# A change to a kernel

A Trainium2 kernel in Tile. Each change is traced through the code before it is run; then its result is given, and at the end why.

## The inputs

From the reference program:

~~~python
D_MODEL = 2048
BATCH = 1
SEQ = 256
DEPTH = 1
CHUNK = 64
LEFT_CHUNKS = 8
BAND = (LEFT_CHUNKS + 1) * CHUNK
MEM_LEN = 256
A_HEADS = 16
A_HEAD_DIM = 64
A_WIDTH = A_HEADS * A_HEAD_DIM
MAX_REL = 128
B_HEADS = 16
QK_NOPE = 128
QK_ROPE = 64
V_HEAD = 128
Q_LORA = 512
KV_LORA = 512
ROPE_THETA = 10000.0
B_WIDTH = B_HEADS * V_HEAD
Q_BLOCK = 128
X_HEADS = 4
X_HEAD_DIM = D_MODEL // X_HEADS
D_FF = 5504
N_BRANCH = 2
IN_SPLITS = (A_WIDTH, 2 * A_WIDTH, 3 * A_WIDTH, 3 * A_WIDTH + Q_LORA,
             3 * A_WIDTH + Q_LORA + KV_LORA + QK_ROPE)
IN_COLS = 3 * A_WIDTH + Q_LORA + KV_LORA + QK_ROPE + N_BRANCH * D_MODEL
ALPHA = (2.0 * DEPTH) ** 0.25
BETA = (8.0 * DEPTH) ** -0.25
LN_EPS = 1e-5
RMS_EPS = 1e-6
NEG_INF = -1e30
kernel_name = 'hybrid_chunked_mla_macaron_deepnorm'
~~~

The reference program's inputs, by name, type and shape:

~~~text
x: float32 [1, 256, 2048]
mem: float32 [1, 256, 2048]
ffn1_w_in: float32 [1, 2048, 11008]
ffn1_w_out: float32 [1, 5504, 2048]
ln_ffn1_g: float32 [1, 2048]
ln_ffn1_b: float32 [1, 2048]
w_in: float32 [1, 2048, 8256]
gate_bias: float32 [1, 4096]
rel_bias: float32 [1, 16, 257]
q_a_norm: float32 [1, 512]
w_q_b: float32 [1, 512, 3072]
kv_a_norm: float32 [1, 512]
w_kv_b: float32 [1, 512, 4096]
w_o_a: float32 [1, 1024, 2048]
w_o_b: float32 [1, 2048, 2048]
w_out: float32 [1, 2048, 2048]
ln_mix_g: float32 [1, 2048]
ln_mix_b: float32 [1, 2048]
mem_ln_g: float32 [1, 2048]
mem_ln_b: float32 [1, 2048]
w_xq: float32 [1, 2048, 2048]
w_xkv: float32 [1, 2048, 4096]
w_xo: float32 [1, 2048, 2048]
ln_x_g: float32 [1, 2048]
ln_x_b: float32 [1, 2048]
ffn2_w_in: float32 [1, 2048, 11008]
ffn2_w_out: float32 [1, 5504, 2048]
ln_ffn2_g: float32 [1, 2048]
ln_ffn2_b: float32 [1, 2048]
~~~

## The kernel

This version passes the check below. Parts that the changes do not touch are left out, as marked.

~~~python
import math
from contextlib import ExitStack, nullcontext
import concourse.bass as bass
import concourse.tile as tile
from concourse import mybir
from concourse.masks import make_identity
from concourse._compat import with_exitstack
F32 = mybir.dt.float32
F32R = mybir.dt.float32r
I32 = mybir.dt.int32
U16 = mybir.dt.uint16
AF = mybir.ActivationFunctionType
ALU = mybir.AluOpType
AX = mybir.AxisListType
PSUM = bass.MemoryType.PSUM
P = 128
S = 256
D = 2048
KT = D // P
D_FF = 5504
NF = D_FF // P
NG = D_FF // 512
F_SPLIT = (24, 19)
SUMS_IN = {2: ("X0", 0), 4: ("X0", 1), 6: None}
AT_FIRST = 4, 6
SUMS_OUT = ({3: ("X1", 0), 5: ("X1", 1), 7: ("X0", 0), 9: ("X0", 1)},
            {3: ("X1", 0), 5: ("X1", 1), 7: ("X0", 0)})
SUMS_GATE, AT_GATE = {**SUMS_IN, 5: ("F", 0)}, ((2, 4, 5, 6), (2, 4, 5, 6), (2, 4, 6), (2, 4, 6))
ORDER_GATE = (0, 2, 1, 4, 5, 3, 6, 7)
# ... lines 30 to 39 stand in the diff
X_HEADS, X_DIM = 4, 512
LORA = 512
MAX_REL = 128
ALPHA = 2.0 ** 0.25
LN_EPS = 1e-5
RMS_EPS = 1e-6
NEG = -1e30
MAGIC = 0x5F3759DF
UNITS = 2
SOON, NEAR, LATE = 400, 100, -400
WARM = 9
HEADS = ("H4", "H5", "X2", "X3")
KEYS = ("X0", "X1", "X2", "X3")
VALUES = ("T0", "T1", "T2", "X0")
QUERIES = ("T2", "T2", "X0", "X1")
PASSES = ((0, 0), (0, 1), (1, 0))
VEC = {}
_n = 0
for _name, _w in (
    ("ln_ffn1_g", KT), ("ln_ffn1_b", KT), ("ln_mix_g", KT), ("ln_mix_b", KT),
    ("mem_ln_g", KT), ("mem_ln_b", KT), ("ln_x_g", KT), ("ln_x_b", KT),
    ("q_a_norm", 4), ("kv_a_norm", 4),
):
    VEC[_name] = (_n, _w)
    _n += _w
N_VEC = _n
GB = ["ln_ffn1", "ln_mix", "ln_x", "ln_ffn2"]
class Act:
    def __init__(self, blocks):
        self.blocks = blocks
    def both(self, kt):
        return self.blocks[kt // 4][:, kt % 4, :, :].rearrange("p a s -> p (a s)")
    def at(self, half, kt):
        return self.blocks[kt // 4][:, kt % 4, half, :]
    def blk(self, half, kt0, n):
        assert kt0 // 4 == (kt0 + n - 1) // 4
        return self.blocks[kt0 // 4][:, kt0 % 4:kt0 % 4 + n, half, :]
class Sums:
    def __init__(self, ap, tags, stage=None):
        self.ap, self.m, self.tags, self.stage = ap, ap.shape[1] // 4, tags, stage
class Kernel:
    def __init__(self, ctx, tc, t, out):
        self.tc, self.nc, self.t, self.out = tc, tc.nc, t, out
        def pool(name, bufs=1, **kw):
            return ctx.enter_context(tc.tile_pool(name=name, bufs=bufs, **kw))
        self.const = pool("const")
        self.wraw = pool("wraw", 3)
        self.whi = pool("whi", UNITS)
        self.wlo = pool("wlo", UNITS)
        self.blocks = pool("blocks")
        self.res = pool("res")
        self.work = pool("work", 4)
        self.small = pool("small", 4)
        self.ps_mm = pool("ps_mm", 4, space=PSUM)
        self.ps_at = pool("ps_at", 4, space=PSUM)
        self.items = []
        self.uid = 0
        self.chain = self.sent = self.last_hi = self.ln_act = None
        self.cut = self.early = False
    def name(self, s):
        self.uid += 1
        return f"{s}_{self.uid}"
    def block(self, tag, shape=(P, 8, S), dt=F32):
        return self.blocks.tile(list(shape), dt, tag=tag, name=self.name(tag))
    def act(self, tags):
        return Act([self.block(g, (P, 4, 2, S), F32R) for g in tags])
# ... lines 106 to 110 left out
        return self.small.tile([P, n], dt, tag=tag, name=self.name(tag), **({"bufs": bufs} if bufs else {}))
# ... lines 112 to 114 left out
        return self.ps_at.tile([P, 512], F32, tag="at", name=self.name("at"))
# ... lines 116 to 126 left out
    def weave(self, main, side, prio=SOON):
        for i in range(len(main) + 1):
            for f in side.get(i, ()):
# ... lines 130 to 132 left out
    def run(self):
        queue = [w if isinstance(w, (tuple, Sums)) else (w, None) for _, ws, _, _ in self.items for w in ws]
        ready, nxt, live = [], 0, 0
# ... lines 136 to 149 left out
        def load(i):
# ... lines 151 to 176 left out
        for fn, ws, held, prio in self.items:
            need = done + len(ws)
            while nxt < len(queue) and ahead(need, held):
                live += slots(queue[nxt])
                ready.append(load(nxt))
                highs.append(self.last_hi)
                nxt += 1
            got = [ready.pop(0) for _ in ws]
# ... lines 185 to 209 left out
    def mm_wide(self, ps, w, x, kts=range(KT), c=0):
        n = len(kts)
        hi, lo = ([v[:, c + j * P:c + (j + 1) * P] for j in range(n)] for v in w)
        for j, kt in enumerate(kts):
            self.nc.tensor.matmul(ps, hi[j], x.both(kt), start=(j == 0), stop=False)
# ... lines 215 to 345 left out
    def ln_steps(self, ln, st, x):
        def steps(tt):
# ... lines 348 to 350 left out
            def quarters(qs):
                def fn():
                    if tt == 0 and qs[0] == 0:
                        x["T"] = self.act(["T0", "T1", "T2", "T3"])
# ... lines 355 to 358 left out
    def gb_apply(self, i, h, qs=range(4)):
        nc = self.nc
        for q in qs:
            cs = slice(q * 512, (q + 1) * 512)
            g, b = self.w2(), self.w2()
            nc.gpsimd.dma_start(g, self.t["gb"][i, 0:1, cs].to_broadcast([P, 512]))
            nc.gpsimd.dma_start(b, self.t["gb"][i, 1:2, cs].to_broadcast([P, 512]))
# ... lines 366 to 386 left out
    def start(self):
        nc, t = self.nc, self.t
        xT = self.act(["T0", "T1", "T2", "T3"])
# ... lines 390 to 393 left out
        xr = self.block("H0", (P, KT // 2, S)), self.block("H1", (P, KT // 2, S))
        v = [xr[k // 4][:, k % 4 * 2:k % 4 * 2 + 2, :] for k in range(KT // 2)]
# ... lines 396 to 399 left out
        for k in range(KT // 2):
            raw = self.raw_tile()
            src = t["ffn1_w_in"][0, :, k * 2048:(k + 1) * 2048]
            n = (512, 1024, 2048)[min(k, 2)]
            for c in range(0, 2048, n):
                nc.sync.dma_start(raw[:, c:c + n], src[:, c:c + n])
            if k + 1 < KT // 2:
                x_load(nc.sync, k + 1)
            for i in range(0, 2, 1 if k == 0 else 2):
                m = 1 if k == 0 else 2
                hi, lo = (xT.blk(a, 2 * k + i, m) for a in (0, 1))
                if k == 0:
                    nc.vector.tensor_copy(hi, v[k][:, i:i + m, :])
                    nc.vector.tensor_tensor(lo, v[k][:, i:i + m, :], hi.bitcast(F32), ALU.subtract)
                else:
                    self.split(v[k], hi, lo)
            if k in AT_FIRST:
                if not qs:
                    qs.update((a, self.group_tile(1)) for a in range(4))
                self.forms_step(fx, SUMS_IN, k, lambda: xT, False)()
                t4 = self.weight_sums(raw, 512, self.block("H5", (P, 2048)))
                w = self.halves(raw[:, 512:], *self.unit()), self.halves(
                    t4, *(self.block(g, (P, 2048), F32R) for g in SUM_HOME[0]))
                self.mm_sums(ps, qs, w, 512, xT, fx[k], 2 * k, k == AT_FIRST[0], k == AT_FIRST[-1])
                continue
            w = self.unit()
            for c in range(0, 2048, 512 if k == 0 else 1024):
                d = c + (512 if k == 0 else 1024)
                self.split(raw[:, c:d], w[0][:, c:d], w[1][:, c:d])
            self.mm_pair(ps, w, 512, xT, (2 * k, 2 * k + 1), k == 0, k == KT // 2 - 1)
        return xT, (ps, qs, fx)
    def load_rest(self):
        nc, t = self.nc, self.t
        with self.tc.issue_after(self.last_load.ins):
            for tt in range(2):
                nc.sync.dma_start(self.h[tt], t["x"][tt])
            nc.sync.dma_start(self.vecs, t["vecs"])
    def rotation(self):
        r = self.w2((P, 2, S))
        self.nc.gpsimd.dma_start(r, self.t["rope"])
        return r
    def raw_tile(self):
        return self.wraw.tile([P, 2048], F32, tag="raw", name=self.name("raw"))
    def unit(self):
        return (self.whi.tile([P, 2048], F32R, tag="hi", name=self.name("hi")),
                self.wlo.tile([P, 2048], F32R, tag="lo", name=self.name("lo")))
    def ffn(self, tag, xT, st, first=None, steps=None, late=None, before=None, tags=None):
        t = self.t
        f0 = bank = 0
        turn = None
        fx = {}
        for half, nf in enumerate(F_SPLIT):
            hid, fh, homes = Act([]), {}, SUMS_OUT[half]
            end = half == len(F_SPLIT) - 1
            form = lambda c, fh=fh, homes=homes, hid=hid: self.forms_step(fh, homes, c, lambda: hid)
            for g in range(-(-nf // 4)):
                j, n = f0 // 4 + g, min(4, nf - 4 * g)
                qs, ps = {}, {}
                if j == 2 and first is not None:
                    self.add(self.load_rest)
                if j == 0 and first is not None:
                    main, (ps, qs, fx) = [], first
                    self.add(lambda qs=qs: self.shared(qs, 512), prio=SOON)
                elif j == 0 and before:
                    main = self.collect(self.first_group, tag, xT, before, ps, fx)
                else:
                    src = t[tag + "_w_in"][j] if n == 4 else t[tag + "_w_in_r"][0]
                    main = self.collect(self.pair_group, bank, src, n * P, KT, xT, SUMS_IN, fx, ps, qs, None, SUM_HOME + ("H5",))
                if turn and n < 4:
                    turn[5] = turn.pop(6)
                self.weave(main, turn or {}, prio=0)
                for c, (home, _) in homes.items():
                    if home == "X1" and c // 2 == g - 1:
                        self.add(form(c))
                hidden, turn = self.hidden(ps, bank, g, n, hid, qs)
                self.add(hidden, prio=SOON)
                if before and 2 <= j < 6:
                    self.add(lambda q=j - 2: self.gb_apply(2, self.h, (q,)), prio=LATE)
                if j == 0 and first is not None:
                    for c in set(SUMS_IN) - set(AT_FIRST):
                        self.add(self.forms_step(fx, SUMS_IN, c, xT, False))
                bank ^= 1
            if end and late:
                self.add(lambda: setattr(self, "cut", True))
            def out(hid=hid):
                x = lambda: hid
                src = [t[tag + "_w_out"][g, :, f0 * 1024:(f0 + nf) * 1024] for g in range(2)]
                self.out_pair(bank, src[0], 0, nf, x, homes, fh, half == 0, st if end else None,
                              SUM_HOME + ("H5",) if end else SUM_HOME)
                if end:
                    self.out_proj(tag + "_w_out_r", nf, x, False, st, steps, tags, 2, cut=tags is None)
                else:
                    self.out_pair(bank ^ 1, src[1], 1, nf, x, homes, fh, half == 0, None)
            main = self.collect(out)
            side = dict(turn)
            if end and late:
                side[len(main) - 6] = [late]
            for c, (home, k) in homes.items():
                if home == "X0":
                    side[4 + 2 * k] = side.get(4 + 2 * k, []) + [form(c)]
            if not end:
                for i in range(2):
                    side[len(main) - 3 + i] = [self.forms_step(fx, SUMS_IN, tuple(SUMS_IN)[i], xT)]
            self.weave(main, side, prio=0)
            turn = None
            f0 += nf
    def out_pair(self, bank, src, g, nk, x, at, fx, scale, st, sums_in=SUM_HOME):
        nc, h = self.nc, self.h
        ps, qs = {}, {}
        def shared():
            for (tt, a), s in qs["add"].items():
                c = (2 * g + a) * 512
                hs = h[tt][:, c:c + 512]
                if scale:
                    nc.vector.scalar_tensor_tensor(hs, hs, ALPHA, s, ALU.mult, ALU.add)
                else:
                    nc.vector.tensor_tensor(hs, hs, s, ALU.add)
        def finish():
            for tt in range(2):
                for a in range(2):
                    self.finish(tt, 2 * g + a, ps[tt, a], scale and not at, st)
        self.pair_group(bank, src, 512, nk, x, at, fx, ps, qs, shared, sums_in)
        self.add(finish)
    def group_tile(self, j):
        return self.at_tile() if j % 2 else self.mm_tile()
    def group_tiles(self, j):
        return {(tt, g): self.group_tile(j) for tt in range(2) for g in range(2)}
    def pair_group(self, bank, src, n, nk, x, at, fx, ps, qs, then=None, sums_in=SUM_HOME, order=None):
        order = range(-(-nk // 2)) if order is None else order
        sums = [c for c in order if c in at]
        for i, c in enumerate(order):
            kts = range(2 * c, min(2 * c + 2, nk))
            ap = src[:, kts[0] * 2 * n:(kts[-1] + 1) * 2 * n]
            if c in at:
                close = i + 1 < len(order) and order[i + 1] in at
                def fn(w, c=c, close=close):
                    if c == sums[0]:
                        qs.update((a, self.group_tile(bank + 1)) for a in range(4))
                    self.mm_sums(ps, qs, w, n, x(), fx[c], 2 * c, c == sums[0], c == sums[-1], close)
# ... lines 539 to 560 left out
    def first_group(self, tag, xT, before, ps, fx):
        t = self.t
        kept = {}
        def part(tt, g, tags=None, held=0, keep=False, again=False):
            def fn(w=None):
                if keep:
                    kept[g] = w
                w = kept.pop(g) if again else w
# ... lines 569 to 585 left out
    def hidden(self, ps, j, g, n, hid, qs):
# ... lines 587 to 602 left out
        def send():
            for tt in range(2):
                self.send(s[tt], u[tt], n * P)
        def turn():
            hid.blocks += self.act([f"H{g}"]).blocks
            for tt in range(2):
                self.join(s[tt], u[tt], n * P)
                hi, lo = (hid.blk(a, 4 * g, n)[:, :, tt * P:(tt + 1) * P] for a in (0, 1))
                self.split(u[tt].rearrange("p (i q) -> p i q", i=n), hi, lo)
        return product, {2: [send], 6: [turn]}
# ... lines 613 to 623 left out
    def out_proj(self, wname, nk, x, scale, st, steps=None, tags=None, n0=0, other=False, cut=False):
# ... lines 625 to 630 left out
        def part(n, tts, i, ps, tags=None, held=0, keep=False, again=False):
            grp = groups[i]
            def fn(w=None):
                if keep:
                    kept[i] = w
                w = kept.pop(i) if again else w
# ... lines 637 to 668 left out
        held = [sum(g is None for g in tags[:j]) for j in range(5)]
# ... lines 670 to 695 left out
    def send(self, s, u, n):
        return self.nc.sync.dma_start_transpose(self.words(s, n).rearrange("p (b q) -> p b q", q=P), self.words(u, n))
    def join(self, s, u, n, behind=None):
        with self.tc.issue_after((behind or self.next_hi).ins):
            self.nc.scalar.copy(self.words(u, n).rearrange("p (c k) -> p k c", k=2),
                                self.words(s, n).rearrange("p (k c) -> p k c", k=2))
# ... lines 702 to 712 left out
    def mixer(self, xT, st, steps):
# ... lines 714 to 717 left out
        def val(n, tts, g, ps, tags=None, held=0, keep=False, again=False):
            def fn(w=None):
                if keep:
                    kept[g] = w
                w = kept.pop(g) if again else w
# ... lines 723 to 735 left out
        first = self.collect(lambda: self.skewed(
            lambda tt, g, **kw: val(0, (tt,), g, ps, **kw), (),
# ... lines 738 to 741 left out
        second = self.collect(lambda: [val(1, (0, 1), g, ps1) for g in range(4)])
# ... lines 743 to 748 left out
        def gate(n):
# ... lines 750 to 760 left out
            self.pair_group(n % 2, t["w_gate"][n], 512, KT, xT, AT_GATE[n], fx, ps, qs, None, SUM_HOME + ("H5",),
# ... lines 762 to 789 left out
        def lat_send(k):
            def fn():
                for tt in range(2):
                    with self.tc.issue_after(self.last_load.ins):
                        self.sent = self.send(self.lat[:, tt, k, :], self.lu[:, k, tt, :], 512)
            return fn
        def lat_join(k):
            def fn():
                if k == 0:
                    self.c = self.act(["X0", "X2"])
                for tt in range(2):
                    self.join(self.lat[:, tt, k, :], self.lu[:, k, tt, :], 512)
# ... lines 802 to 808 left out
        self.pair_group(0, t["w_lat"][0], 512, KT, xT, SUMS_IN, fx, lps, lqs, None, SUM_HOME + ("H5",))
# ... lines 810 to 814 left out
        def kpe(w):
            both = w[0].rearrange("p (k m) -> p k m", k=KT)
            with self.prio(SOON):
                nc.scalar.copy(both[:, :, 64:], w[1].rearrange("p (k m) -> p k m", k=KT)[:, :, 64:].bitcast(F32))
            rope = self.rotation()
            ps = self.at_tile()
            for kt in range(KT):
                nc.tensor.matmul(ps, both[:, kt, :], xT().both(kt), start=(kt == 0), stop=(kt == KT - 1))
# ... lines 823 to 836 left out
        def a_proj(i, side=((), ())):
# ... lines 838 to 843 left out
            for k in range(2):
                self.add(one(k), t["w_qk"][i, k])
                for f in side[k]:
                    self.add(f)
        def scores(parts, spans_q):
            ps = self.at_tile()
            for c0, tt, nk in spans_q:
                for j, (q, k) in enumerate(parts):
                    nc.tensor.matmul(ps[:, c0:c0 + nk], q[:, tt * P:(tt + 1) * P], k[:, :nk],
                                     start=(j == 0), stop=(j == len(parts) - 1))
            return ps
# ... lines 855 to 864 left out
        def a_scores(i):
            def fn():
                load_rel(i + 1)
                for j in range(2):
                    bias = rel["t"][:, i % 2, j, :]
                    rows = slice(64 * j, 64 * j + 64)
                    ps = scores([(qk[i, 0][rows], qk[i, 1][rows])], CAUSAL)
# ... lines 872 to 881 left out
        def a_send(i):
            def fn():
                for j in range(2):
                    with self.tc.issue_after(self.last_load.ins):
                        self.sent = self.send(sc[i, j], pt[i, j], 3 * P)
            return fn
        def a_join(i):
            return lambda: [self.join(sc.pop((i, j)), pt[i, j], 3 * P, rot_hi[0] if rot_hi else None) for j in range(2)]
        def a_trans(i):
            def fn():
                for j in range(2):
                    pt[i, j] = self.transpose_p(sc.pop((i, j)), (0, P, 2 * P))
# ... lines 894 to 897 left out
        def a_out(i):
            def fn():
# ... lines 900 to 904 left out
                for j in range(2):
                    c = (2 * i + j) * A_DIM
                    pv(ps[64 * j:64 * j + 64], lambda kt: va["t"][:, kt, c:c + A_DIM], pt.pop((i, j)))
# ... lines 908 to 944 left out
        def b_proj(h):
# ... lines 946 to 954 left out
            def fn(w=None):
                if h % 2 == 0:
                    kept[h + 1] = w
                else:
                    w = kept.pop(h)
# ... lines 960 to 965 left out
        def b_scores(h, held):
            def fn():
                ps = scores([(bq.pop((h, 0)), bq.pop((h, 1))),
# ... lines 969 to 984 left out
        def b_send(h):
            def fn():
                with self.tc.issue_after(self.last_load.ins):
                    self.sent = self.send(bsc[h], bpt[h], 3 * P)
            return fn
        def b_join(h):
            return lambda: self.join(bsc.pop(h), bpt[h], 3 * P, bexp[min(h + 2, B_HEADS - 1)])
        def b_out(h):
            def fn():
                if h == 0:
                    oB["t"] = Act([])
                if h % 4 == 0:
                    oB["t"].blocks += self.act([("T2", "T3", "H4", "T1")[h // 4]]).blocks
                ps = self.at_tile()
                pv(ps, lambda kt: bv["t"][:, h // 4 % 2, kt, h % 4 * P:h % 4 * P + P], bpt.pop(h))
                self.split(ps[:, :S], oB["t"].at(0, h), oB["t"].at(1, h))
            return fn
        for i in range(NA):
            side = [[lat_send(0)], [], [lat_join(0)], [lat_join(1)]][2 * i:2 * i + 2] if i < 2 else ([], [])
            if i == 0:
                side[1].append(lat_send(1))
            if i > 1:
                side[0].extend(f(i - 2) for f in (a_send, a_join))
                side[1].append(a_out(i - 2))
            if i + 1 < NA:
                a_proj(i + 1, side)
            else:
                self.items += rope_items[:2]
                for f in side[0]:
                    self.add(f)
                self.items += rope_items[2:]
                for f in side[1]:
# ... lines 1017 to 1058 left out
        def out_b(g):
# ... lines 1060 to 1070 left out
            def send(n):
                def fn():
                    for tt in range(2):
                        v = gates[2 * g + n][:, tt]
                        with self.tc.issue_after(self.last_load.ins):
                            self.sent = self.send(v[:, 1, :], v[:, 0, :], 512)
                return fn
            def turn(n):
                def fn():
                    mix.blocks += self.act([("X0", "X1", "T0", "X3")[2 * g + n]]).blocks
                    for tt in range(2):
                        v = gates[2 * g + n][:, tt]
                        self.join(v[:, 1, :], v[:, 0, :], 512)
# ... lines 1084 to 1086 left out
            self.pair_group(g, t["w_o_b"][g], 512, KT, lambda: oB["t"], AT_YB[g], fb, ps, qs, None,
                            (("H5", "X2"), "X3"))
            self.add(done, prio=SOON)
            if g:
                return {1: [send(0)], 3: [turn(0), send(1)], 5: [turn(1)]}
            return {2: [send(0)], 4: [send(1)], 5: [turn(0)], 6: [turn(1)]}
        main = self.collect(lambda: out_a(0))
        self.weave(main, ends, prio=0)
        out_a(1)
        for c in (2, 4, 6):
            self.add(self.forms_step(fb, SUMS_YB, c, lambda: oB["t"]))
        side = out_b(0)
        last = {}
        main = self.collect(lambda: last.update(out_b(1)))
        self.weave(main, side, prio=0)
        def out():
            for g in range(2):
                self.out_pair(g, t["w_out"][g], g, KT, lambda: mix, (), None, True, st)
        side = self.mem_norm()
        for i, fs in last.items():
            side.setdefault(i, []).extend(fs)
        self.weave(self.collect(out), side, prio=0)
    def mem_norm(self):
        nc, t = self.nc, self.t
        e = self.mem = {}
        def load():
            e["m"] = [self.block(f"T{1 + tt}", (P, D)) for tt in range(2)]
            e["raw"] = [self.block(g) for g in ("T3", "H4")]
            for j in range(2):
                nc.gpsimd.dma_start(e["m"][j], t["mem"][j])
            for j in range(2):
                nc.gpsimd.dma_start(e["raw"][j], t["memT"][:, 8 * j:8 * j + 8, :])
        def stat(tt):
            def fn():
                if tt == 0:
                    e["diag"] = self.w2((P, 4, P))
                    e["ones"] = self.w1((P, P))
                    nc.gpsimd.memset(e["ones"], 1.0)
                st = self.ln_begin()
                with self.tc.issue_after(self.last_lo.ins):
                    for n in range(4):
                        self.ln_piece(st, e["m"][tt], n)
                kept = self.chain
                mean, r, _ = self.ln_scale(st)
                self.chain = kept
                for k, v in enumerate((mean, r)):
                    nc.vector.tensor_scalar(e["diag"][:, 2 * k + tt, :], self.ident, v, None, ALU.mult)
                if tt:
                    e["mT"] = self.act(["H0", "H1", "H2", "H3"])
            return fn
        def spread():
            ps = self.at_tile()
            with self.tc.issue_after(self.last_mm.ins):
                for j in range(4):
                    nc.tensor.matmul(ps[:, j * P:(j + 1) * P], e["ones"], e["diag"][:, j, :], start=True, stop=True)
            e["mr"] = self.w2((P, 2, 1, S))
            nc.scalar.copy(e["mr"].rearrange("p a o s -> p (a o s)"), ps)
        def quarter(q):
            def fn():
                v = e["raw"][q // 2][:, q % 2 * 4:q % 2 * 4 + 4, :]
                for k, op in enumerate((ALU.subtract, ALU.mult)):
                    nc.vector.tensor_tensor(v, v, e["mr"][:, k].to_broadcast([P, 4, S]), op)
                for j in range(4):
                    kt = 4 * q + j
                    nc.scalar.activation(v[:, j, :], v[:, j, :], AF.Identity,
                                         bias=self.vec("mem_ln_b", kt), scale=self.vec("mem_ln_g", kt))
                self.split(v, e["mT"].blk(0, 4 * q, 4), e["mT"].blk(1, 4 * q, 4))
            return fn
        return {0: [load], 2: [stat(0)], 6: [stat(1)], 8: [spread], 9: [quarter(0)], 11: [quarter(1)], 13: [quarter(2)], 14: [quarter(3)]}
    def turned_norm(self, ln, st, x):
        nc, e, got = self.nc, {}, {}
        def scale(tt):
            def fn():
                if tt == 0:
                    x["T"] = self.act(["T0", "T1", "T2", "T3"])
                got[tt] = self.ln_scale(st[tt])
            return fn
        def planes(tt, q):
            def fn():
                if tt == 0:
                    e[q] = self.block(("X2", "X3", "H5", "H4")[q], (P, 2, 2, 512))
                mean, r, nb = got[tt]
                hs = self.h[tt][:, q * 512:(q + 1) * 512]
                nc.vector.tensor_scalar(hs, hs, mean, r, ALU.subtract, ALU.mult)
                with self.tc.issue_after(self.next_hi.ins):
                    self.planes(hs, e[q][:, tt, 0, :], 512)
            return fn
        def send(tt, q):
            def fn():
                v = e[q][:, tt]
                with self.tc.issue_after(self.last_load.ins):
                    self.sent = self.send(v[:, 1, :], v[:, 0, :], 512)
            return fn
        def join(tt, q):
            def fn():
                v = e[q][:, tt]
                self.join(v[:, 1, :], v[:, 0, :], 512)
                f, a = (v[:, i, :].rearrange("p (j c) -> p j c", j=4) for i in range(2))
                for j in range(4):
                    kt = 4 * q + j
                    g, b = self.vec(ln + "_g", kt), self.vec(ln + "_b", kt)
                    if j % 2 == 0:
                        nc.scalar.activation(a[:, j], f[:, j], AF.Identity, bias=b, scale=g)
                    else:
                        nc.vector.tensor_scalar(a[:, j], f[:, j], g, b, ALU.mult, ALU.add)
                self.split(a, *(x["T"].blk(s, 4 * q, 4)[:, :, tt * P:(tt + 1) * P] for s in (0, 1)))
            return fn
        return scale, planes, send, join
    def cross(self, xT, st, norm, steps_out):
        nc, t, e = self.nc, self.t, self.mem
        q, k, v, sc, pt, o, turned = {}, {}, {}, {}, {}, {}, {}
        fq, fv, fx = {}, {}, {}
        m, x = lambda: e["mT"], lambda: o["t"]
        def key(j):
            def fn(w):
                if j == 0:
                    k["t"] = Act([])
                if j % 4 == 0:
                    k["t"].blocks += self.act([KEYS[j // 4]]).blocks
                ps = self.at_tile() if j in (6, 7, 8, 9, 10) else self.mm_tile()
                self.mm_wide(ps, w, m())
                self.split(self.total(ps), k["t"].at(0, j), k["t"].at(1, j))
            self.add(fn, t["w_xk"][j])
        def query(g):
            ps, qs = {}, {}
            def done():
                turned[g] = self.block(("H4", "H5")[g], (P, 2, 2, 512))
                for tt in range(2):
                    for a in range(2):
                        p = qs["add"][tt, a]
                        nc.vector.tensor_tensor(p, p, ps[tt, a], ALU.add)
                        self.planes(p, turned[g][:, a, tt, :], 512)
            def send(tt):
                def fn():
                    for a in range(2):
                        with self.tc.issue_after(self.last_load.ins):
                            self.sent = self.send(qs["add"][tt, a], turned[g][:, a, tt, :], 512)
                return fn
            def join(tt):
                return lambda: [self.join(qs["add"][tt, a], turned[g][:, a, tt, :], 512) for a in range(2)]
            self.pair_group(g, t["w_xq"][g], 512, KT, xT, AT_XQ[g], fq, ps, qs, None,
                            SUM_HOME)
            self.add(done, prio=SOON)
            return {1: [send(0)], 3: [send(1)], 4: [join(0)], 6: [join(1)]}
        def ready(h):
            def fn():
                q[h] = self.act([QUERIES[h]])
                for tt in range(2):
                    with self.tc.issue_after(self.next_hi.ins):
                        self.split(turned[h // 2][:, h % 2, tt, :].rearrange("p (j c) -> p j c", j=4),
                                   *(q[h].blk(a, 0, 4)[:, :, tt * P:(tt + 1) * P] for a in (0, 1)))
            return fn
        def val(g):
# ... lines 1240 to 1248 left out
            self.pair_group(0, t["w_xv"][g], 512, KT, m, AT_XV[g], fv, ps, qs, None,
                            (("T0", "T1"),) if g else SUM_HOME + ("T2",))
            self.add(done, prio=SOON)
        def scores(h):
            def fn():
                ps = self.at_tile()
                for tt in range(2):
                    for j in range(4):
                        for i, (a, b) in enumerate(PASSES):
                            nc.tensor.matmul(ps[:, tt * S:(tt + 1) * S], q[h].at(a, j)[:, tt * P:(tt + 1) * P],
                                             k["t"].at(b, 4 * h + j), start=(j + i == 0), stop=(j == 3 and i == 2))
                sc[h] = self.w2()
                with self.prio(NEAR):
                    self.softmax(sc[h], ((0, S), (S, 2 * S)), src=ps,
                                 scale=float(1.0 / math.sqrt(X_DIM)))
                if h == 2:
                    pt["u"] = self.block("T2", (P, 2, 512))
                pt[h] = self.w2() if h < 2 else pt["u"][:, h - 2, :]
                self.planes(sc[h], pt[h], 512)
            return fn
        def send(h):
            def fn():
                with self.tc.issue_after(self.last_load.ins):
                    self.sent = self.send(sc[h], pt[h], 512)
            return fn
        def join(h):
            def fn():
                s, u = sc.pop(h), pt[h]
                self.join(s, u, 512)
                if h == 2:
                    pt["r"] = self.block("X1", (P, 2, 2, 512), F32R)
                pt[h] = [self.w2(dt=F32R) for _ in range(2)] if h < 2 else [pt["r"][:, h - 2, a, :] for a in (0, 1)]
                self.split(u.rearrange("p (t k c) -> p k t c", t=2, k=2),
                           *(a.rearrange("p (k t c) -> p k t c", t=2, k=2) for a in pt[h]))
            return fn
        def out(h):
            def fn():
                if h == 0:
                    o["t"] = Act([])
                o["t"].blocks += self.act([HEADS[h]]).blocks
                for j in range(4):
                    ps = self.mm_tile() if h > 1 else self.at_tile()
                    for kt in range(2):
                        for i, (a, b) in enumerate(PASSES):
                            nc.tensor.matmul(ps[:, :S], v[h][:, a, kt, j * P:(j + 1) * P],
                                             pt[h][b][:, kt * S:(kt + 1) * S],
                                             start=(kt + i == 0), stop=(kt == 1 and i == 2))
                    self.split(ps[:, :S], o["t"].at(0, 4 * h + j), o["t"].at(1, 4 * h + j))
            return fn
        form_q = lambda c: self.forms_step(fq, SUMS_XQ, c, xT)
        form_v = lambda c: self.forms_step(fv, SUMS_XV, c, m)
        form = lambda c: self.forms_step(fx, SUMS_XO, c, x)
        gb = lambda i: lambda: self.gb_apply(1, self.h, (i,))
        def group(build, side, *args):
            got = {}
            main = self.collect(lambda: got.update(build(*args) or {}))
            self.weave(main, side, prio=0)
            return got
        def both(one, two):
            return {i: one.get(i, []) + two.get(i, []) for i in {*one, *two}}
        def keys(a, b):
            for j in range(a, b):
                key(j)
        scale, planes, nsend, njoin = norm
        group(keys, {0: [scale(0), scale(1)], 1: [planes(0, 0), planes(1, 0)],
                     2: [nsend(0, 0), nsend(1, 0), planes(0, 1)], 3: [planes(1, 1), nsend(0, 1), njoin(0, 0)],
                     4: [nsend(1, 1), njoin(1, 0), planes(0, 2)], 5: [planes(1, 2), nsend(0, 2), njoin(0, 1)],
                     6: [nsend(1, 2), njoin(1, 1), planes(0, 3)], 7: [planes(1, 3), nsend(0, 3), njoin(0, 2)],
                     8: [nsend(1, 3), njoin(1, 2)]}, 0, 8)
# ... lines 1318 to 1326 stand in the diff
            self.out_proj("w_xo_r", KT, x, True, st, steps_out, (
                ("T0", "T1", "early"), ("T2", "T3", "early"), ("H0", "H1", "early"), ("H2", "H3", "early")), 2)
        self.weave(self.collect(all_items), {1: [out(2), out(3), form(2)], 2: [form(4)], 4: [form(6)]}, prio=0)
    def final_steps(self, st):
        nc, t, h = self.nc, self.t, self.h
        e = {}
        def load():
            e["gb"] = [self.block(f"T{j}", (P, D)) for j in range(2)]
            with self.tc.issue_after(self.last_load.ins):
                for j in range(2):
                    nc.sync.dma_start(e["gb"][j], t["gb"][3, j:j + 1, :].to_broadcast([P, D]))
            for q in range(3):
                hs = h[1][:, q * 512:(q + 1) * 512]
                nc.vector.tensor_tensor(hs, hs, e["gb"][0][:, q * 512:(q + 1) * 512], ALU.mult)
        def put(tt, c, n, src, r):
            hs = h[tt][:, c:c + n]
            with self.tc.issue_after(e["last"].ins) if "last" in e else nullcontext():
                got = nc.vector.scalar_tensor_tensor(hs, src, r, e["gb"][1][:, c:c + n], ALU.mult, ALU.add)
            if tt:
                e["last"] = got
            (nc.sync if c // n % 2 else nc.scalar).dma_start(self.out[0, tt * P:(tt + 1) * P, c:c + n], hs)
        def centre(nm):
            hs, g = h[1][:, 3 * 512:], e["gb"][0]
            ps = [self.group_tile(q) for q in range(3)]
            with self.tc.issue_after(self.last_mm.ins):
                for q in range(3):
                    nc.tensor.matmul(ps[q], self.ident, h[1][:, q * 512:(q + 1) * 512], start=True, stop=False)
            diag = self.w1((P, P))
            nc.scalar.mul(diag, self.ident, nm)
            for q in range(3):
                nc.tensor.matmul(ps[q], diag, g[:, q * 512:(q + 1) * 512], start=False, stop=True)
            nc.scalar.activation(hs, hs, AF.Identity, bias=nm)
            nc.gpsimd.tensor_tensor(hs, hs, g[:, 3 * 512:], ALU.mult)
            return ps + [hs]
        def steps(tt):
            def fn():
                if tt:
                    got = {}
                    mean, r, nm = self.ln_scale(st[tt], lambda nm: got.update(v=centre(nm)))
                    for q in (0, 1, 3, 2):
                        n = 256 if q == 2 else 512
                        for c in range(0, 512, n):
                            put(1, q * 512 + c, n, got["v"][q][:, c:c + n], r)
                    return
                mean, r, nm = self.ln_scale(st[tt])
                for q in (3, 0, 1, 2):
                    hs = h[tt][:, q * 512:(q + 1) * 512]
                    nc.vector.scalar_tensor_tensor(hs, hs, mean, e["gb"][0][:, q * 512:(q + 1) * 512],
                                                   ALU.subtract, ALU.mult)
                    put(0, q * 512, 512, hs, r)
            return [fn], [], []
        return load, steps
    def build(self):
        self.setup()
        xT0, ps0 = self.start()
        x = {"T": xT0}
        xT = lambda: x["T"]
        st = [None, None]
        ln = [self.ln_steps(n, st, x) for n in ("ln_ffn1", "ln_mix", "ln_x")]
        self.ffn("ffn1", xT, st, ps0, ln[0], tags=(
            ("T0", "T1", "early"), ("T2", "T3", "early"), ("X0", "X1", "early"), ("X2", "X3", "early")))
        self.mixer(xT, st, ln[0])
        self.cross(xT, st, self.turned_norm("ln_mix", st, x), ln[2])
        load, fin = self.final_steps(st)
        self.ffn("ffn2", xT, st, None, fin, load, ln[2](1))
        for f in fin(1)[0]:
# ... lines 1393 to 1416 left out
def _layout(i):
# ... lines 1418 to 1422 left out
    r["xT"] = x.T.reshape(KT, P, S).transpose(1, 0, 2)
    r["mem"] = mem.reshape(2, P, D)
    r["memT"] = mem.T.reshape(KT, P, S).transpose(1, 0, 2)
# ... lines 1426 to 1432 left out
        at = [*SUMS_OUT[0], *(F_SPLIT[0] // 2 + c for c in SUMS_OUT[1])]
# ... lines 1434 to 1451 left out
    both = np.concatenate([nope(wq[:, :, :NOPE]), nope(wkv[:, :, :NOPE])], 2)
    r["w_nope"] = both.reshape(-1, 2, P, 2 * LORA).transpose(0, 2, 1, 3).reshape(-1, P, 4 * LORA)
# ... lines 1454 to 1461 left out
    r["w_xv"] = _pairs(*_halves(a["w_xkv"][0][:, D:]), 512, AT_XV)
# ... lines 1463 to 1468 left out
    r["gb"] = np.stack([np.concatenate([a[n + "_g"], a[n + "_b"]], 0) for n in GB], 0)
# ... lines 1470 to 1490 left out
~~~

## The check

Each version is built for the chip and then run in the instruction-level simulator with its race detector on. The run must end, and the outputs must be finite and agree with the reference within bounds. A version can fail by a data race, a semaphore race, a deadlock, NaN or inf, wrong values, a read of memory that it has not written, or a refusal by the build. The simulator fills memory that was never written with NaN and refuses most reads of bytes that still belong to an earlier tile. Tile gives a tile its slot at its first write; tiles of one tag take their slots in the order in which the code first writes them, while other ready work may be reordered; a deadlock over slots is found when the kernel is built.

## Change 1, to the kernel above

~~~diff
--- before.py
+++ after.py
@@ -30,10 +30,10 @@
 SUMS_YB = {4: ("T0", 0), 6: ("T0", 1), 2: None}
 AT_YB = (2, 4, 6), (4, 6)
 SUMS_XQ = {4: ("H5", 0), 6: ("H5", 1), 2: None}
-SUMS_XV = {4: ("T3", 0), 6: ("T3", 1), 2: None}
+SUMS_XV = {4: ("T3", 0), 6: ("T3", 1), 2: ("F", 0)}
 SUMS_XO = {2: None, 4: ("H2", 0), 6: ("H2", 1)}
 AT_XQ = (4, 6), (2, 4, 6)
-AT_XV = (2, 4, 6), (4, 6)
+AT_XV = (2, 4, 6), (2, 4, 6)
 SUM_HOME = ("X2", "X3"),
 A_HEADS, A_DIM = 16, 64
 B_HEADS, NOPE, ROPE, V_DIM = 16, 128, 64, 128
@@ -1318,9 +1318,9 @@
         side = group(query, {1: [njoin(0, 3)], 2: [njoin(1, 3), form_q(4)], 4: [form_q(6)], 6: [form_q(2)]}, 0)
         side = group(query, both(side, {4: [form_v(2)]}), 1)
         group(val, both(side, {2: [form_v(4)], 4: [form_v(6)]}), 0)
-        group(keys, {0: [ready(0)], 2: [scores(0), gb(0)], 3: [send(0), ready(1)], 4: [gb(1)], 5: [join(0), scores(1)],
-                     6: [out(0), ready(2), send(1), gb(2)], 8: [join(1)]}, 8, KT)
-        group(val, {1: [out(1), ready(3), scores(2)], 3: [send(2), scores(3), gb(3)], 5: [join(2), send(3)],
+        group(keys, {0: [ready(0)], 1: [gb(0)], 2: [scores(0), ready(1)], 3: [send(0)], 4: [scores(1)], 5: [join(0), send(1)],
+                     6: [out(0), ready(2)], 7: [join(1)], 8: [gb(1)]}, 8, KT)
+        group(val, {0: [out(1)], 1: [ready(3), scores(2)], 2: [gb(2)], 3: [send(2), scores(3), gb(3)], 5: [join(2), send(3)],
                     7: [join(3)]}, 1)
         def all_items():
             self.out_pair(1, t["w_xo"][0], 0, KT, x, SUMS_XO, fx, True, st, (("T0", "T1"), "T3"))
~~~

### Trace

1. The hunks, in order.
   - `SUMS_XV[2]` goes from `None` to `("F", 0)`: the c=2 form of `mem` gets a block home.
   - `AT_XV[1]` gains 2. The second value group does sums at c=2, 4, 6, and `_pairs` on the host gets the same tuple.
   - In `group(keys, ..., 8, KT)`, `gb`, `ready`, `scores`, `send` and `join` move.
   - In `group(val, ..., 1)`, `out(1)` moves from 1 to 0 and `gb(2)` is new at 2. `scores(3)` stays at 3.
   - Among the tags touched: F, H5, T0, T1, T2, X0, X1, the work tiles and PSUM tag `at`.

2. Does form c=2 have a writer before both readers? `4: [form_v(2)]` runs in query group 1. `pair_group` reads `fx[c]` with the shared dictionary `fv` in both value groups. `SUMS_GATE` already uses `5: ("F", 0)`, and the mixer precedes cross. `forms_step` is left out, but home and index have the same form. The persistent home suits two readers.

3. Does the host layout agree? `_pairs(..., 512, AT_XV)` takes the same constant as the device's `AT_XV[g]`. `AT_XQ[1]` is also (2,4,6), with one home pair and no stage. No mismatch appears.

4. Keys group order: `ready(0)` at 0, `scores(0)` and `ready(1)` at 2, `send(0)` at 3, `scores(1)` at 4, `join(0)` and `send(1)` at 5, `out(0)` and `ready(2)` at 6, `join(1)` at 7. Is `ready(1)` early a T2 problem? `QUERIES` puts q[0] and q[1] both in T2. `ready(1)` follows `scores(0)`, the last reader of q[0]. q[2] takes X0, the block of keys 0–3, last read by `scores(0)`. That order closes.

5. Value group 1, weight homes `("T0","T1")`. v[0] and v[1] live in T0 and T1. `out(0)` is in the keys group and `out(1)` now stands before main item 0. The first sum is item 2. With `UNITS = 2`, a load ahead by two from `out(1)` would cover items 0 and 1. `ahead` is left out, but no printed line puts the c=2 load before `out(1)`.

6. Value group 1, PSUM. `pair_group(0, ...)` at `c == sums[0]` runs `qs.update((a, self.group_tile(bank + 1)) for a in range(4))`. Bank 0 gives `group_tile(1)`, which is `at_tile()`. `ps_at` has 4 buffers, so the four sums take every `at` slot.
   - Before the change, sums[0] = 4. `scores(2)` (side 1) and `scores(3)` (side 3) were traced before item 4.
   - Now sums[0] = 2. The order is `scores(2)` at 1, item 2 takes four `at` tiles, then `scores(3)` at 3 calls `ps = self.at_tile()`, a fifth.
   
   The sums accumulate at c=2, 4, 6, so no `qs` tile is released before item 6 and its evacuation.

7. Is that only a delay? Other matmuls can pass a waiting one, so items 3 to 6 may run. A cycle needs the evacuation of `qs` to depend on `scores(3)`.
   - In `query`, `qs["add"][tt, a]` is the destination of `self.send`, a DMA transpose. The Trainium skill's PSUM page says DMA cannot touch PSUM, so the four `add` tiles are in SBUF, each [P, 512].
   - The line that allocates them is left out. The same-sized `w2()` of `work` is the evident candidate, but not proven.
   - `scores(3)` does `sc[h] = self.w2()`, first written by the softmax of its PSUM. `gb(3)` then takes two more. Work tiles first written after item 6 come later in tag order than sc[3].
   
   If `add` is in that tag, evacuation waits for sc[3], sc[3] waits for scores(3), and scores(3) waits for an `at` slot that evacuation frees.

8. A second chain through T2. `VALUES[2]` is "T2", so v[2] is written by `done`. `pt["u"]` is also T2, and pt[3] lies in it until `join(3)`. v[2] therefore waits for `scores(3)`. If `done` splits into v directly from tiles that hold up the sums, that closes a cycle too. X1 adds delay: `pt["r"]` in `join(2)` needs q[3], also X1, to be read by `scores(3)`.

9. Do other groups with sums from c=2 and bank 0 show the same pattern? Value group 0 has (2,4,6), but its sides are sends, joins and forms, with no `at_tile`. Query group 1 uses bank 1, whose sums are in `mm`. Only value group 1 asks for an `at` tile while four sums are open.

10. The changed values look sound, and homes F, T0 and T1 close on printed lines. The leading fault is the `at` slot taken in step 6, joined to the work-tile order in step 7. It would be found as a slot deadlock when the kernel is built. The residual doubt is the unseen home of `add`: elsewhere than the work tag, `scores(3)` would merely be late. The forecast is a deadlock.

Verdict before the run: it deadlocks (chance of passing: 30 in 100).

### Result

The version deadlocked.

~~~text
DeadlockException: Deadlock detected!
Tile at_2024_13092 (needed by I-13093, InstMatmult from kernel.py::1258) is waiting for a slot of tag 'at' of pool 'ps_at' (bufs=4); all of that tag's slots are held by at_2016_13056, at_2017_13057, at_2018_13058, at_2019_13059.
Tile X1_2039_13206 (needed by I-13207, InstTensorCopy from kernel.py::199) is waiting for a slot of tag 'X1' of pool 'blocks' (bufs=1); all of that tag's slots are held by X1_2003_12968.
If the tiles on a line above must be live at the same time, raise bufs= for their tag or give some of them another tag.
  line 1487, in kernel: with tile.TileContext(nc) as tc:
~~~

## Trying a fix

Step 6 found it: at_2016 to at_2019 are the four sums opened at c=2, and at_2024 is the tile of `scores(3)`. X1_2039, likely `pt["r"]`, waits for X1_2003, `q[3]`. `scores(3)` must precede the first sum item.

~~~diff
--- before.py
+++ after.py
@@ -1321,5 +1321,5 @@
         group(keys, {0: [ready(0)], 1: [gb(0)], 2: [scores(0), ready(1)], 3: [send(0)], 4: [scores(1)], 5: [join(0), send(1)],
                      6: [out(0), ready(2)], 7: [join(1)], 8: [gb(1)]}, 8, KT)
-        group(val, {0: [out(1)], 1: [ready(3), scores(2)], 2: [gb(2)], 3: [send(2), scores(3), gb(3)], 5: [join(2), send(3)],
+        group(val, {0: [out(1)], 1: [ready(3), scores(2)], 2: [gb(2), scores(3)], 3: [send(2), gb(3)], 5: [join(2), send(3)],
                     7: [join(3)]}, 1)
         def all_items():
~~~

Both score tiles now come before the four sums in the order of tag `at`, and the softmax of each can free them; no later side of this group asks for `at`. The order of the printed `w2()` calls stays the same. `q[3]` is then read, so `pt["r"]` can take X1. The risks are left-out allocations in `softmax`, the unseen home of `add`, and a race that the deadlock hid. A pass is likelier than not. Chance of passing: 82 in 100.

The patched version passed the check.

The run confirms that tracing `scores(3)` before item 2 lets the build finish and every output agree; the patched version was not run on a chip. The patch cures the fault. It keeps the whole sum change and gives up only the later place of `scores(3)`, one side step. The run does not show by itself that X1_2039 is `pt["r"]`, nor which wait kept the sums open. No printed line shows another place that needs mending.

## Why change 1 failed

The deciding rule, from the stated check, is that tiles of one tag are first written in the order of the code, so a tile cannot pass earlier ones that hold all its slots. Before the change the sums of value group 1 opened at item 4, after `scores(3)`, so they waited for its slot and not the reverse. The edge by which closing the sums waited on `scores(3)` is not shown.

On a chip. The build stops while the instructions are being ordered, so no program exists and nothing reaches a chip.

The trace in hindsight. The forecast was right. Step 6 decided it. Step 9's "Only value group 1 asks for an `at` tile while four sums are open" is not proven: `w_lat` and the gates also use `pair_group` with sums from c=2 on bank 0, and the lines around them are partly left out. Step 8 calls X1 "delay"; the message lists it as one of the two stuck waits. Steps 7 and 8 guess at left-out lines; the message names neither a work tag nor T2, so the closing edge stays open. Step 5's load-ahead also rests on left-out lines. The patched version keeps the F home and the new `AT_XV`, and its pass bears out steps 2 and 3.

To carry over. When sums are opened earlier in a woven group, count the PSUM tiles they hold against the tag's `bufs`, and check whether any side step between the new opening and the close asks for the same tag. If one does and the close may wait on it, trace it before the opening or after the close. A step on which nothing in the close depends is only late.
